# Transformer layer with chunked and differential attention, convolutional FFN and embedding gate

A Trainium2 kernel in raw Bass, and a series of changes to it. Each change is traced through the code, then its result is given.

The kernel runs one transformer layer as five engine programs in a `Block`, ordered only by semaphores. PE projects and scores into PSUM, with operands kept as high and low float32r parts and multiplied by the three products of `SPLIT3`; ACT makes high parts by copies and DVE makes low parts by subtractions. In the differential-attention rounds, `n` runs over 32 tiles: PE scores into banks 1 to 4, DVE adds the bias and finds extremes, ACT takes exponentials, and PE turns the result into bank 5 onward. gpsimd normalises each output into `y_t`, PE turns it into the columns that `y_bank` names, and ACT and DVE split it into `mix_dst`. Later loops finish the output projection and apply the feed-forward part and the embedding gate.

## The inputs

The reference program's inputs, by name, type and shape:

~~~text
x: float32 [1, 1024, 1024]
p: float32 [1, 1, 1024, 256]
w_in: float32 [1, 1024, 2304]
w_out: float32 [1, 1024, 1024]
sinks: float32 [1, 8]
lambda_q: float32 [1, 2, 64]
lambda_k: float32 [1, 2, 64]
subln_gain: float32 [1, 128]
rel_bias: float32 [32, 12]
norm_mix: float32 [1, 1024]
norm_ffn: float32 [1, 1024]
norm_ple: float32 [1, 1024]
w_ffn_in: float32 [1, 1024, 5632]
conv_w: float32 [1, 3, 2816]
conv_b: float32 [1, 2816]
w_ffn_out: float32 [1, 2816, 1024]
w_ple: float32 [1, 256, 1024]
w_ple_gate: float32 [1, 1024, 1024]
norm_final: float32 [1024]
~~~

## The kernel

This version passes the check below. Parts that the changes do not touch are left out, as marked.

~~~python
import math
from contextlib import ExitStack
import numpy as np
import concourse.bass as bass
from concourse import mybir
F32 = mybir.dt.float32
F32R = mybir.dt.float32r
ALU = mybir.AluOpType
ACT = mybir.ActivationFunctionType
AX = mybir.AxisListType
P = 128
D = 1024
SEQ = 1024
KD = D // P
NT = SEQ // P
CHUNK = 64
NCH = SEQ // CHUNK
HD = 64
AH, AKV, BH = 8, 2, 4
NB, MAXD = 32, 128
DFF = 2816
NF = DFF // P
DPLE = 256
KP = DPLE // P
EPS = 1e-6
LAMBDA_INIT = 0.8 - 0.6 * math.exp(-0.3 * 0)
Q_SCALE = HD ** -0.5
QA0, KA0, VA0 = 0, 512, 640
QB0, KB0, VB0 = 768, 1280, 1792
HALF = 512
REL0 = 255
NREL = 384
FAR_BUCKET = NB // 2 - 1
LOWEST = -3.0e38
HIGHEST = 3.0e38
MASKED = 1e30
SPLIT3 = ((0, 0), (0, 1), (1, 0))
def bucket_one_hot():
    rel = np.arange(NREL) - REL0
    nb = NB // 2
    n = np.abs(rel)
    exact = nb // 2
    nf = np.maximum(n, 1).astype(np.float32)
    large = exact + (np.log(nf / np.float32(exact)) / np.float32(math.log(MAXD / exact))
                     * np.float32(nb - exact)).astype(np.int32)
    large = np.minimum(large, nb - 1)
    bucket = np.where(rel > 0, nb, 0) + np.where(n < exact, n, large)
    return (bucket[None, :] == np.arange(NB)[:, None]).astype(np.float32)
def build(nc, x, p, w_in, w_out, sinks, lambda_q, lambda_k, subln_gain, rel_bias, norm_mix, norm_ffn,
# ... lines 50 to 55 left out
    def sb(stack, name, shape, dt=F32):
        return stack.enter_context(nc.sbuf_tensor(name, shape, dt))
    sems = {}
    def sem(name):
        sems[name] = ctx.enter_context(nc.semaphore(name))
        return sems[name]
# ... lines 62 to 65 left out
    ps = ctx.enter_context(nc.psum_tensor("ps", [P, 8, HALF], F32))
# ... lines 67 to 102 left out
    V_CUT = 3 * P
# ... lines 104 to 115 left out
    def wo(k, part):
        if k < 2:
            return act_t[:, part, 2 + k, :]
        at = {4: (0, 1), 5: (2, 3), 6: (4, 5), 2: (11, 12), 3: (13, 14), 7: (8, 15)}[k][part] * D
        return wbuf[:, at:at + D]
# ... lines 121 to 137 left out
    S = type("S", (), sems)
    def ring(name, n):
        return [ctx.enter_context(nc.semaphore(f"{name}{k}")) for k in range(n)]
# ... lines 141 to 151 left out
    NTILE = len(tiles)
    NUNIT = 2 * NTILE
    FIRST_UNITS = 7
    w_count = np.cumsum([16 * len(t) for t in tiles]).tolist()
    NA, NBS = 2 * NT, BH * NT
    POOL_SPLITS = 6
    HALVES = 2 * (NUNIT - FIRST_UNITS)
    def a_fill(n):
        return n if n < NA + 2 else None
    def b_fill(n):
        return NA + 2 + n if n < HALVES - NA - 2 else None
    def turned_with(n):
        if n % NT == 0:
            return ()
        ms = (n - 5, n - 4) if n % NT == 1 else (n - 4,)
        return tuple(m for m in ms if 0 <= m < NBS)
    def y_bank(n, m):
        at = 5 * HALF + P * ((n - 1) % NT + 1 if n <= NBS else 0) + P * (m - turned_with(n)[0])
        return psf[:, at:at + P]
    C_ROWS = 2
    C_FROM = 22
    VIA_DRAM = 2 * NT
    def c_units(n):
        if n < C_FROM:
            return ()
        if n < NBS:
            return (n - C_FROM,)
        first = NBS - C_FROM + 2 * (n - NBS)
        return tuple(c for c in (first, first + 1) if c < 2 * NT)
    def c_bank(c):
        return c % 2 if c > NBS - C_FROM else 0
    O_ROWS = (4, 5, 6, 2, 3, 7)
    WO_ORDER = (0, 1) + O_ROWS
    WO_SPLITS = {20: (0,), 21: (1,), 25: (2,), 26: (3,), NBS: (4,), NBS + 2: (5,), NBS + 3: (6,)}
    def mix_dst(m, part):
        hh, i = m // NT, m % NT
        if m < VIA_DRAM:
            return mst[:, m % 2, part, 0:P]
        return act_t[:, part, 4 + hh, i * P:(i + 1) * P]
    def e_a(n):
        return e_t[:, n % 3 // 2, n % 3 % 2, HALF:2 * HALF]
    def first_key(n, c):
        return HD if n % NT == 0 and c == 0 else 0
    def tile_dst(j, half, part):
        sl = slice(HALF * half, HALF * (half + 1))
        if j == 0:
            return k_a[:, part, sl]
        st, u = (j - 1) // 2, (j - 1) % 2
        if st < 2:
            return q_a[:, st, part, NCH // 2 * half:NCH // 2 * (half + 1), u, :]
        return qk[:, st % 2, u, part, sl]
    def unit_src(u):
        src = ps[:, unit_bank(u), :]
        return src.rearrange("p (c q) -> p c q", q=CHUNK) if 1 <= u // 2 <= 4 else src
    def unit_scale(j):
        if j == 0 or (j > 4 and j % 2 == 0):
            return None
        return Q_SCALE if j <= 4 else -Q_SCALE
    def far_view(w):
        return psf[:, HALF:5 * HALF].rearrange("p (m x) -> p m x", m=2)[:, :, 0:w]
    def unit_bank(u):
        return u % 2 if u < FIRST_UNITS else 0
    w_in_v = w_in.rearrange("(k p) n -> p k n", p=P)
    w_fi = w_ffn_in.rearrange("(k p) n -> p k n", p=P)
    def row(v, n):
        return bass.AP(v.tensor, v.offset, [[0, P], [1, n]])
    def bits(ap):
        return ap.bitcast(F32)
    block = ctx.enter_context(nc.Block())
    @block.sync
    def _(sp):
        sp.dma_start(x_in[:, 0, :], x[0:P, :]).then_inc(x_loaded[0], 16)
        sp.dma_start(g_mix[:, :], row(norm_mix, D)).then_inc(S.gain_in, 16)
        def load_v(r):
            c = VB0 + P * r if r < 4 else VA0
            if r == 4:
                sp.wait_ge(S.wv_lo, 1)
            sp.dma_start(raws[r], w_in_v[:, :, c:c + P]).then_inc(wv_loaded[r], 16)
# ... lines 230 to 244 left out
        def load_w(j):
            if j == 0:
                sp.wait_ge(S.wv_lo, 3)
            else:
                sp.wait_ge(S.w_lo, j)
            at = 0
            for c, n in tiles[j]:
                sp.dma_start(w_raw[:, :, at:at + n], w_in_v[:, :, c:c + n]).then_inc(S.w_loaded, 16)
                at += n
        for t in range(2, NT):
# ... lines 255 to 293 left out
        def mix_a_back(kt, done):
            g, st = kt // 2, kt % 2
            for l in range(2):
                for e in range(2):
                    at = P * (2 * g + e)
                    sp.dma_start(bits(act_t[HD * e:HD * e + HD, l, kt, :]).rearrange("d (t q) -> d t q", q=P),
                                 mix_a[st * NT:(st + 1) * NT, :, l, at:at + P].rearrange("t d q -> d t q")
                                 ).then_inc(done, 16)
        def mix_b_back(hh, done):
            for l in range(2):
                sp.dma_start(bits(act_t[:, l, 4 + hh, :]).rearrange("d (i q) -> d i q", q=P),
                             mix_b[hh * NT:(hh + 1) * NT, :, l, :].rearrange("i d q -> d i q")).then_inc(done, 16)
        def residual(t):
            sp.dma_start(h[:, t, :], x[t * P:(t + 1) * P, :]).then_inc(x_again[t], 16)
        def load_wo(j):
            k = WO_ORDER[j]
            if j >= 3:
                sp.wait_ge(S.wo_lo, j - 2)
            sp.dma_start(raw[:, j % 3, :], w_out[k * P:(k + 1) * P, :]).then_inc(raw_loaded[j % 3], 16)
        for n in range(VIA_DRAM):
            sp.wait_ge(S.b_ylo, n + 1)
            sp.dma_start(mix_b[n], bits(mst[:, n % 2])).then_inc(b_stored[n % 2], 16)
            if n in (0, 4):
                load_w(11 + n // 4)
            if n == 10:
                sp.wait_ge(S.a_pv, NA)
                sp.wait_ge(S.a_stored, 16 * NA)
                for j in range(3):
                    load_wo(j)
        sp.wait_ge(S.unit_done, NUNIT)
        mix_a_back(0, S.mix_c)
        mix_a_back(1, S.mix_c)
        sp.wait_ge(S.w_lo, NTILE)
        residual(0)
        residual(1)
        sp.wait_ge(b_stored[0], 16 * (VIA_DRAM // 2))
        sp.wait_ge(b_stored[1], 16 * (VIA_DRAM // 2))
        mix_b_back(0, S.mix_45)
        mix_b_back(1, S.mix_45)
# ... lines 333 to 340 left out
        sp.dma_start(g_ffn[:, :], row(norm_ffn, D)).then_inc(S.gffn_in, 16)
        def load_in(f, at):
            sp.dma_start(raw[:, 0, :].rearrange("p (k n) -> p k n", k=KD), at(w_fi, f)).then_inc(S.rin, 16)
            sp.dma_start(raw[:, 1, :].rearrange("p (k n) -> p k n", k=KD), at(w_fi, f, NF)).then_inc(S.rin, 16)
        def cols_at(w, f, skip=0):
            return w[:, :, bass.ds((f + skip) * P, P)]
# ... lines 347 to 354 left out
        def load_g(r):
            src = w_ple_gate[r * P:(r + 1) * P, :] if r < KD else w_ple[(r - KD) * P:(r - KD + 1) * P, :]
            sp.dma_start(raw[:, (KD + r) % 3, :], src).then_inc(raw_loaded[(KD + r) % 3], 16)
# ... lines 358 to 380 left out
        sp.wait_ge(S.o_stored, 16 * NT)
        sp.wait_ge(b_stored[0], 16 * (VIA_DRAM // 2))
        sp.wait_ge(b_stored[1], 16 * (VIA_DRAM // 2))
    @block.gpsimd
    def _(pool):
        nc.gpsimd.memset(ident[:, :], 0.0).then_inc(S.pool_self, 1)
        nc.gpsimd.memset(stat[:, 63:64], -0.5).then_inc(S.pool_self, 1)
        pool.wait_ge(S.pool_self, 2)
        nc.gpsimd.affine_select(out=ident[:, :], in_=ident[:, :], compare_op=ALU.not_equal, fill=1.0, base=0,
                                pattern=[[-1, P]], channel_multiplier=1).then_inc(S.ident_ready, 1)
        def power(src, dst, ready, done, n):
            pool.wait_ge(ready, n + 1)
            nc.gpsimd.tensor_tensor(dst, src, stat[:, 63:64], ALU.pow).then_inc(done, 1)
        for t in range(NT):
            power(stat[:, t:t + 1], stat[:, 8 + t:9 + t], S.ms0, S.pow0, t)
        chain = [2]
        def link(ins):
            chain[0] += 1
            ins.then_inc(S.pool_self, 1)
            pool.wait_ge(S.pool_self, chain[0])
        for n in range(NBS):
            o, st = o_t[:, :], 16 + 3 * (n % 2)
            pool.wait_ge(S.b_part, n + 1)
            if n >= 1:
                pool.wait_ge(S.b_y, n)
            nc.gpsimd.tensor_tensor(o, o_sb[:, 0, :], o_sb[:, 1, :], ALU.add).then_inc(S.b_sum, 1)
            pool.wait_ge(S.b_sq, n + 1)
            link(nc.gpsimd.tensor_scalar(stat[:, st + 1:st + 2], stat[:, st:st + 1], 1.0 / P, EPS, ALU.mult, ALU.add))
            link(nc.gpsimd.tensor_tensor(stat[:, st + 2:st + 3], stat[:, st + 1:st + 2], stat[:, 63:64], ALU.pow))
            if n == 0:
                pool.wait_ge(S.consts_scaled, 1)
            link(nc.gpsimd.tensor_scalar(o, o, stat[:, st + 2:st + 3], None, ALU.mult))
            if n >= 2:
                pool.wait_ge(S.b_yturned, n - 1)
            nc.gpsimd.tensor_tensor(y_t[n % 2], o, g_sub[:, :], ALU.mult).then_inc(S.b_y, 1)
        for t in range(NT):
            power(stat[:, t:t + 1], stat[:, 8 + t:9 + t], S.ms1, S.pow1, t)
# ... lines 418 to 429 left out
    def _(act):
        def copy(dst, src, done, scale=1.0):
            nc.scalar.activation(dst, src, ACT.Copy, scale=scale).then_inc(done, 1)
        def square(src, junk, acc, done):
            nc.scalar.activation(junk, src, ACT.Square, accum_out=acc).then_inc(done, 1)
        def split_v(r):
            act.wait_ge(wv_loaded[r], 16)
            copy(wv[:, 0, :, P * r:P * r + P], raws[r], S.wv_hi)
        def split_w(j):
            act.wait_ge(S.w_loaded, w_count[j])
            if j == 1:
                act.wait_ge(S.vproj, NT)
            if j >= 2:
                act.wait_ge(S.unit_done, 2 * (j - 1))
            copy(w_sl[:, j % 2, 0], w_raw[:, :, :], S.w_hi)
        for t in range(NT + 2):
            if t < NT:
# ... lines 447 to 452 left out
            if t == 0:
                for r in range(4):
                    split_v(r)
                act.wait_ge(S.cols_t, 1)
                copy(cols[:, :], ps[:, 7, 0:4 * NF], S.act_self)
                act.wait_ge(S.brow_t, 1)
                copy(brow[:, :], ps[0:AH + BH, 6, 0:NREL], S.brow_ready)
            if t == 1:
                split_v(4)
            if t == 5:
                split_w(0)
            if 1 <= t <= NT:
                act.wait_ge(S.tr0, t)
                b = 2 * ((t - 1) % 2)
                copy(act_t[:, 0, :, (t - 1) * P:t * P], ps[:, b:b + 2, :].rearrange("p b (k n) -> p (b k) n", k=4),
                     S.xhi0)
            if t >= 2:
# ... lines 470 to 473 left out
                nc.scalar.activation(v_b[:, u, 3, 0:P], ps[:, 6 + u % 2, 0:P], ACT.Copy)
                copy(v_a[:, u, 0, :], ps[:, 6 + u % 2, P:2 * P], S.vhi)
        def unit_hi(u):
            j, half = u // 2, u % 2
            act.wait_ge(S.unit_done, u + 1)
            copy(tile_dst(j, half, 0), unit_src(u), S.unit_hi, unit_scale(j) or 1.0)
        split_w(1)
        act.wait_ge(S.consts_ready, 1)
# ... lines 482 to 487 left out
        def after_unit(u):
            if u % 2 == 1 and next_w[0] < NTILE:
                split_w(next_w[0])
                next_w[0] += 1
        def b_exps(n):
            pr, w = n % 2, P * (n % NT + 1)
            o = 32 + 16 * pr
            if n >= 2:
                act.wait_ge(S.b_diff, n - 1)
                act.wait_ge(S.b_turned, n - 1)
            for m in range(2):
                at = HALF * (1 + 2 * m)
                act.wait_ge(S.b_max, 2 * n + m + 1)
                nc.scalar.activation(e_t[:, pr, m, 0:w], psf[:, at:at + w], ACT.Exp, scale=-1.0,
                                     bias=small[:, o + 2 + m:o + 3 + m],
                                     accum_out=small[:, o + 8 + m:o + 9 + m]).then_inc(S.b_exp, 1)
        def wo_hi(x):
            act.wait_ge(raw_loaded[x % 3], 16 * (x // 3 + 1))
            if x == 0:
                act.wait_ge(S.unit_done, NUNIT)
            if x == 2:
                act.wait_ge(S.b_scores, 2 * (NBS - NT))
            if x == 4:
                act.wait_ge(S.b_scores, 2 * NBS)
            if x == 5:
                act.wait_ge(S.b_pv, NBS)
            copy(wo(WO_ORDER[x], 0), raw[:, x % 3, :], S.wo_hi)
        def fill_hi(part):
            if part is not None and part % 2 == 1:
                unit_hi(FIRST_UNITS + part // 2)
                after_unit(FIRST_UNITS + part // 2)
        for n in range(NA + 3):
            o = 32 * (n % 2)
            if n >= 3:
                m = n - 3
                act.wait_ge(S.a_pv, m + 1)
                if m >= 1:
                    act.wait_ge(S.a_stored, 16 * m)
                copy(mst_a[0:HD, 0, :], ps[0:HD, 6 + m % 2, :], S.a_ohi)
            if 2 <= n <= NA + 1:
                m = n - 2
                act.wait_ge(S.a_turned, m + 1)
                copy(a_t[:, 0, 0:HALF], ps[:, 5, :], S.a_thi)
            if n < NA:
                act.wait_ge(S.a_logits, n + 1)
                for j in range(4):
                    k0 = first_key(n, j % 2)
                    ex = e_a(n)[:, P * j + k0:P * (j + 1)]
                    nc.scalar.activation(ex, ex, ACT.Exp, bias=small[:, o + 4 + j:o + 5 + j],
                                         accum_out=small[:, o + 12 + j:o + 13 + j])
                nc.scalar.activation(small[:, o + 16:o + 20], small[:, o + 8:o + 12], ACT.Exp).then_inc(S.a_exp, 1)
            fill_hi(a_fill(n))
            if NA <= n < NA + 2:
                b_exps(n - NA)
        def pending_w(n):
            part = b_fill(n - 1) if n >= 1 else None
            if part is not None and part % 2 == 1:
                after_unit(FIRST_UNITS + part // 2)
        for n in range(NBS + 5):
            if 2 <= n <= NBS + 1:
                act.wait_ge(S.b_turned, n - 1)
            for m in turned_with(n - 1):
                act.wait_ge(S.b_yturned, turned_with(n - 1)[-1] + 1)
                if 2 <= m < VIA_DRAM:
                    act.wait_ge(b_stored[m % 2], 16 * (m // 2))
                if m == VIA_DRAM:
                    act.wait_ge(S.unit_done, NUNIT)
                copy(mix_dst(m, 0), y_bank(n - 1, m), S.b_yhi)
            if 2 <= n <= NBS + 1:
                m = n - 2
                w = P * (m % NT + 1)
                act.wait_ge(S.b_turned, m + 1)
                if m >= 1:
                    act.wait_ge(S.b_pv, m)
                if m == 4:
                    act.wait_ge(S.a_stored, 16 * NA)
                copy(a_t[:, 0, 0:w], psf[:, 5 * HALF:5 * HALF + w], S.b_thi)
            if 3 <= n <= NBS + 2:
                m = n - 3
                act.wait_ge(S.b_pv, m + 1)
                if m >= 1:
                    act.wait_ge(S.b_sq, m)
                act.wait_ge(S.b_diff, m + 1)
                col = 32 + 16 * (m % 2) + 12
                nc.scalar.activation(o_sb[:, :, :], ps[:, 7, 0:2 * P].rearrange("p (a q) -> p a q", a=2), ACT.Copy,
                                     scale=small[:, col:col + 1]).then_inc(S.b_part, 1)
            pending_w(n)
            if 2 <= n < NBS:
                b_exps(n)
            part = b_fill(n)
            if part is not None and part % 2 == 1:
                unit_hi(FIRST_UNITS + part // 2)
            if 3 <= n <= NBS + 2:
                m = n - 3
                act.wait_ge(S.b_sum, m + 1)
                square(o_t[:, :], sq_out, stat[:, 16 + 3 * (m % 2):17 + 3 * (m % 2)], S.b_sq)
            for x in WO_SPLITS.get(n, ()):
                wo_hi(x)
        def f_split_hi(f, s, first=False, last=False):
            if not last:
                act.wait_ge(S.rin, 32 * f + 32)
            if not first:
                act.wait_ge(S.rout, 16 * f)
            for j in range(3):
                if (first and j == 2) or (last and j < 2):
                    continue
                ins = nc.scalar.activation(wf[:, 1 - s, 0, j, :], raw[:, j, :], ACT.Copy)
            ins.then_inc(S.f_hi, 1)
        wo_hi(KD - 1)
        for t in range(NT + 1):
# ... lines 598 to 604 left out
            if t >= 1:
                act.wait_ge(S.tr1, t)
                b = 4 + 2 * ((t - 1) % 2)
                copy(act_t[:, 0, :, (t - 1) * P:t * P], ps[:, b:b + 2, :].rearrange("p b (k n) -> p (b k) n", k=4),
                     S.xhi1)
        def wg_split(r):
            act.wait_ge(raw_loaded[(KD + r) % 3], 16 * ((KD + r) // 3 + 1))
            if r == KD:
                act.wait_ge(S.f_out, 2 * NT * (NF - 1))
            dst = act_t[:, 0, r, :] if r < KD else wp[:, 0, r - KD, :]
            copy(dst, raw[:, (KD + r) % 3, :], S.wg_hi)
        def f_act(f, s, last=False):
            act.wait_ge(S.f_in, f + 1)
            copy(a_buf[:, 2:2 + SEQ], ps[:, 0:2, :].rearrange("p b n -> p (b n)"), S.a_copied)
            if last:
                wg_split(0)
                wg_split(1)
                wg_split(2)
            act.wait_ge(S.conv_done, f + 1)
            nc.scalar.activation(gel[:, :], conv[:, :], ACT.Gelu).then_inc(S.gelu_done, 1)
            act.wait_ge(S.u_ready, f + 1)
            copy(ut[:, s, 0, :], conv[:, :], S.u_hi)
        act.wait_ge(S.oproj, NT)
        f_split_hi(1, 1)
# ... lines 629 to 642 left out
        def ple_norm(t):
            act.wait_ge(S.h_add, 2 * NT * (NF - 1) + 2 * (t + 1))
            if t >= 1:
                act.wait_ge(S.tr2, t)
            square(h[:, t, :], xs[:, 0, :], stat[:, 56 + t % 2:57 + t % 2], S.sq2)
        def ple_hi(t):
            act.wait_ge(S.tr2, t + 1)
            if t >= 2:
                act.wait_ge(S.pp_done, t - 1)
            else:
                act.wait_ge(S.f_out, 2 * NT * (NF - 1 + t))
            nc.scalar.activation(ut[:, t % 2, 0, :], ps[:, 0:2, :].rearrange("p b n -> p (b n)"), ACT.Copy)
            copy(pt[:, t % 2, 0, :], ps[:, 2, 0:DPLE], S.xhi2)
        for r in range(3, 5):
            wg_split(r)
# ... lines 658 to 676 left out
    def _(dve):
        self_n = [0]
        def link(ins):
            self_n[0] += 1
            ins.then_inc(S.dve_self, 1)
            dve.wait_ge(S.dve_self, self_n[0])
        def low(dst, src, hi, done, scale=None):
            if scale is None:
                ins = nc.vector.tensor_tensor(dst, src, hi.bitcast(F32), ALU.subtract)
            else:
                ins = nc.vector.scalar_tensor_tensor(out=dst, in0=src, scalar=scale, in1=hi.bitcast(F32),
                                                     op0=ALU.mult, op1=ALU.subtract)
            if done is not None:
                ins.then_inc(done, 1)
            return ins
        def mean_eps(src, dst, width, done):
            nc.vector.tensor_scalar(dst, src, 1.0 / width, EPS, ALU.mult, ALU.add).then_inc(done, 1)
        def split_v(r):
            dve.wait_ge(S.wv_hi, r + 1)
            dst = wv[:, :, :, P * r:P * r + P]
            low(dst[:, 1], raws[r], dst[:, 0], S.wv_lo)
        def split_w(j):
            dve.wait_ge(S.w_hi, j + 1)
            low(w_sl[:, j % 2, 1], w_raw[:, :, :], w_sl[:, j % 2, 0], S.w_lo)
# ... lines 701 to 737 left out
        for j in range(2):
            nc.vector.reduce_sum(lamt[:, j:j + 1], lqk[:, j], AX.X)
        for e in range(2):
            rows = slice(HD * e, HD * e + HD)
            link(nc.vector.tensor_copy(
                sinkt[rows, 0:4].rearrange("p (s g) -> p s g", s=2),
                sink_row[rows, :].rearrange("p (g s e) -> p s g e", g=2, s=2)[:, :, :, e]))
        nc.vector.tensor_scalar(sinkt[:, 4:8], sinkt[:, 0:4], -1.0, None, ALU.mult).then_inc(S.consts_ready, 1)
        def unit_lo(u):
            j, half = u // 2, u % 2
            dve.wait_ge(S.unit_hi, u + 1)
            low(tile_dst(j, half, 1), unit_src(u), tile_dst(j, half, 0), S.unit_lo,
                unit_scale(j))
# ... lines 751 to 756 left out
        def after_unit(u):
            if u % 2 == 1 and next_w[0] < NTILE:
                split_w(next_w[0])
                next_w[0] += 1
        dve.wait_ge(S.act_self, 2)
        link(nc.vector.tensor_tensor(lamt[:, 4:5], lamt[:, 3:4], lamt[:, 2:3], ALU.subtract))
        link(nc.vector.tensor_scalar(lamt[:, 5:6], lamt[:, 4:5], -LAMBDA_INIT, None, ALU.add))
        dve.wait_ge(S.bias_in, 16 * (BH + 8 + 1))
        link(nc.vector.tensor_scalar(g_sub[:, :], g_sub[:, :], 1.0 - LAMBDA_INIT, None, ALU.mult))
        for hb in range(BH):
            ins = nc.vector.tensor_scalar(bias_b[:, hb, :], bias_b[:, hb, :], farc[:, hb:hb + 1], -1.0,
                                          ALU.subtract, ALU.mult)
        link(ins)
        nc.vector.memset(bias_b[0:HD, :, P + HD:2 * P], MASKED).then_inc(S.consts_scaled, 1)
        dve.wait_ge(S.consts_scaled, 1)
        def b_diffs(m):
            q = m % 2
            w = P * (m % NT + 1)
            o = 32 + 16 * q
            dve.wait_ge(S.b_exp, 2 * m + 2)
            if m >= 2:
                dve.wait_ge(S.b_part, m - 1)
            link(nc.vector.reciprocal(small[:, o + 12:o + 14], small[:, o + 8:o + 10]))
            link(nc.vector.scalar_tensor_tensor(out=small[:, o + 14:o + 15], in0=small[:, o + 13:o + 14],
                                                scalar=lamt[:, 5:6], in1=small[:, o + 8:o + 9], op0=ALU.mult,
                                                op1=ALU.mult))
            nc.vector.scalar_tensor_tensor(out=e_t[:, q, 0, 0:w], in0=e_t[:, q, 1, 0:w],
                                           scalar=small[:, o + 14:o + 15], in1=e_t[:, q, 0, 0:w],
                                           op0=ALU.mult, op1=ALU.add).then_inc(S.b_diff, 1)
        def b_logits(n):
            hb, i, pr = n // NT, n % NT, n % 2
            w = P * (i + 1)
            nw = min(w, 2 * P)
            o = 32 + 16 * pr
            for m in range(2):
                at = HALF * (1 + 2 * m)
                dve.wait_ge(S.b_scores, 2 * n + m + 1)
                if w > nw:
                    link(nc.vector.tensor_reduce(small[:, o + m:o + m + 1], psf[:, at:at + w - nw], axis=AX.X, op=ALU.min))
                near = psf[:, at + w - nw:at + w]
                nc.vector.tensor_tensor_reduce(
                    out=near, in0=near, in1=bias_b[:, hb, 2 * P - nw:2 * P], scale=1.0,
                    scalar=small[:, o + m:o + m + 1] if w > nw else HIGHEST, op0=ALU.add, op1=ALU.min,
                    accum_out=small[:, o + 2 + m:o + 3 + m]).then_inc(S.b_max, 1)
        def wo_low(x):
            dve.wait_ge(S.wo_hi, x + 1)
            low(wo(WO_ORDER[x], 1), raw[:, x % 3, :], wo(WO_ORDER[x], 0), S.wo_lo)
        def c_add(c):
            sl = slice(HALF * (c % 2), HALF * (c % 2 + 1))
            dve.wait_ge(x_again[c // 2], 16)
            dve.wait_ge(S.c_done, c + 1)
            nc.vector.tensor_tensor(h[:, c // 2, sl], ps[:, c_bank(c), :], h[:, c // 2, sl], ALU.add).then_inc(S.c_added, 1)
        def fill_lo(part):
            if part is not None and part % 2 == 1:
                unit_lo(FIRST_UNITS + part // 2)
                after_unit(FIRST_UNITS + part // 2)
        for n in range(NA + 3):
            if n < NA:
                s = n // NT
                o = 32 * (n % 2)
                dve.wait_ge(S.a_scores, n + 1)
                if n >= 3:
                    dve.wait_ge(S.a_turned, n - 2)
                for j in range(4):
                    g, c = j // 2, j % 2
                    k0 = first_key(n, c)
                    ins = nc.vector.tensor_tensor_reduce(
                        out=e_a(n)[:, P * j + k0:P * (j + 1)],
                        in0=ps[:, 1 + 2 * (n % 2) + g, P * c + k0:P * (c + 1)],
                        in1=bias_a[:, s, g, k0:P], scale=1.0, scalar=LOWEST, op0=ALU.add, op1=ALU.max,
                        accum_out=small[:, o + j:o + j + 1])
                    if k0:
                        nc.vector.memset(e_a(n)[:, P * j:P * j + k0], 0.0)
                link(ins)
                sink = [sinkt[:, 4 * x + 2 * s:4 * x + 2 * s + 2].unsqueeze(2).to_broadcast([P, 2, 2]) for x in range(2)]
                mx, neg, dif = (small[:, o + 4 * x:o + 4 * x + 4].rearrange("p (g c) -> p g c", g=2) for x in range(3))
                link(nc.vector.scalar_tensor_tensor(out=neg, in0=mx, scalar=-1.0, in1=sink[1], op0=ALU.mult,
                                                    op1=ALU.min))
                nc.vector.tensor_tensor(dif, neg, sink[0], ALU.add).then_inc(S.a_logits, 1)
            if n >= 3:
# ... lines 837 to 842 left out
                low(a_t[:, 1, 0:HALF], ps[:, 5, :], a_t[:, 0, 0:HALF], S.a_tlo)
            if 1 <= n <= NA:
                m = n - 1
                o = 32 * (m % 2)
                dve.wait_ge(S.a_exp, m + 1)
                link(nc.vector.tensor_tensor(small[:, o + 20:o + 24], small[:, o + 12:o + 16], small[:, o + 16:o + 20],
                                             ALU.add))
                link(nc.vector.reciprocal(small[:, o + 24:o + 28], small[:, o + 20:o + 24]))
                ex = e_a(m).rearrange("p (j k) -> p j k", j=4)
                nc.vector.tensor_tensor(ex, ex, small[:, o + 24:o + 28].unsqueeze(2).to_broadcast([P, 4, P]),
                                        ALU.mult).then_inc(S.a_probs, 1)
            fill_lo(a_fill(n))
            if n == NA:
                b_logits(0)
            if n == NA + 1:
                b_diffs(0)
                b_logits(1)
        def pending_w(n):
            part = b_fill(n - 1) if n >= 1 else None
            if part is not None and part % 2 == 1:
                after_unit(FIRST_UNITS + part // 2)
        for n in range(NBS + 5):
            if 2 <= n <= NBS:
                b_diffs(n - 1)
            if 2 <= n <= NBS + 1:
                m = n - 2
                w = P * (m % NT + 1)
                dve.wait_ge(S.b_thi, m + 1)
                low(a_t[:, 1, 0:w], psf[:, 5 * HALF:5 * HALF + w], a_t[:, 0, 0:w], S.b_tlo)
            for m in turned_with(n - 1):
                dve.wait_ge(S.b_yhi, turned_with(n - 1)[-1] + 1)
                low(mix_dst(m, 1), y_bank(n - 1, m), mix_dst(m, 0), S.b_ylo)
            if 2 <= n < NBS:
                b_logits(n)
            pending_w(n)
            part = b_fill(n)
            if part is not None and part % 2 == 1:
                unit_lo(FIRST_UNITS + part // 2)
            for c in c_units(n):
                c_add(c)
            for x in WO_SPLITS.get(n, ()):
                wo_low(x)
        def f_split_lo(f, s, first=False, last=False):
            dve.wait_ge(S.f_hi, f + 1)
            for j in range(3):
                if (first and j == 2) or (last and j < 2):
                    continue
                ins = low(wf[:, 1 - s, 1, j, :], raw[:, j, :], wf[:, 1 - s, 0, j, :], None)
            ins.then_inc(S.f_lo, 1)
        wo_low(KD - 1)
        dve.wait_ge(S.gffn_in, 16)
        for t in range(NT + 1):
            if t < NT:
                b = 2 * (t % 2)
                dve.wait_ge(S.oproj, t + 1)
                nc.vector.tensor_tensor(h[:, t, :], ps[:, b:b + 2, :].rearrange("p b n -> p (b n)"), h[:, t, :],
                                        ALU.add).then_inc(S.h_mid, 1)
                dve.wait_ge(S.sq1, t + 1)
                mean_eps(stat[:, 56 + t % 2:57 + t % 2], stat[:, t:t + 1], D, S.ms1)
                dve.wait_ge(S.pow1, t + 1)
                nc.vector.scalar_tensor_tensor(out=xs[:, t % 2, :], in0=h[:, t, :], scalar=stat[:, 8 + t:9 + t],
# ... lines 904 to 916 left out
            def tap(j):
                return cols[:, bass.ds(f + NF * j, 1)]
# ... lines 919 to 939 left out
        def f_adds(f, g0=0, g1=2 * NT):
            for g in range(g0, g1):
                t, half = g // 2, g % 2
                sl = slice(HALF * half, HALF * half + HALF)
                dve.wait_ge(S.f_out, 2 * NT * f + (g + 1))
                nc.vector.tensor_tensor(h[:, t, sl], ps[:, 4 + g % 4, :], h[:, t, sl], ALU.add).then_inc(S.h_add, 1)
# ... lines 946 to 948 left out
        with dve.Fori(0, (NF - 4) // 2) as i:
            for d in range(2):
# ... lines 951 to 953 left out
                f_split_lo(f + 2, (1 + d) % 2)
        at = [0]
        def adds(count):
            f_adds(NF - 2, at[0], at[0] + count)
            at[0] += count
        for f in range(NF - 3, NF):
            if f < NF - 1:
                f_adds(f - 1)
                f_dve(f, f % 2)
            else:
                adds(3)
                f_dve(f, f % 2, adds)
                adds(2 * NT - at[0])
            if f + 2 <= NF:
                f_split_lo(f + 2, f % 2, last=f + 2 == NF)
        def ple_norm(t):
            dve.wait_ge(S.sq2, t + 1)
            mean_eps(stat[:, 56 + t % 2:57 + t % 2], stat[:, 20 + t:21 + t], D, S.ms2)
            dve.wait_ge(S.pow2, t + 1)
            nc.vector.scalar_tensor_tensor(out=xs[:, 0, :], in0=h[:, t, :], scalar=stat[:, 28 + t:29 + t],
                                           in1=g_ple[:, :], op0=ALU.mult, op1=ALU.mult).then_inc(S.xs2_ready, 1)
        def ple_lo(t):
            dve.wait_ge(S.xhi2, t + 1)
            low(ut[:, t % 2, 1, :], ps[:, 0:2, :].rearrange("p b n -> p (b n)"), ut[:, t % 2, 0, :], None)
            low(pt[:, t % 2, 1, :], ps[:, 2, 0:DPLE], pt[:, t % 2, 0, :], S.xlo2)
# ... lines 979 to 988 left out
        for t in range(NT + 1):
# ... lines 990 to 1007 left out
            if t + 1 < NT:
                ple_lo(t + 1)
    @block.tensor
    def _(pe):
        def mm(dst, lhs, rhs, start, stop):
            return nc.tensor.matmul(dst, lhs, rhs, start=start, stop=stop)
        pe.wait_ge(S.ident_ready, 1)
        pe.wait_ge(S.cols_in, 32)
        nc.tensor.transpose(ps[:, 7, 0:4 * NF], prow[0:4 * NF, :], ident[0:4 * NF, 0:4 * NF]).then_inc(S.cols_t, 1)
        pe.wait_ge(S.onehot_in, 32)
        mm(ps[0:AH + BH, 6, 0:NREL], relb[:, :], oneh[:, :], True, True).then_inc(S.brow_t, 1)
        def turn8(src, bank, done):
            for k in range(KD):
                ins = nc.tensor.transpose(psf[:, bank * HALF + k * P:bank * HALF + (k + 1) * P],
                                          src[:, k * P:(k + 1) * P], ident[:, :])
            ins.then_inc(done, 1)
# ... lines 1024 to 1045 left out
        def unit(u, part=None):
# ... lines 1047 to 1061 left out
            if part != 0:
                ins.then_inc(S.unit_done, 1)
        def c_unit(c):
            t, half = c // 2, c % 2
            if c == 0:
                pe.wait_ge(S.wo_lo, C_ROWS)
                pe.wait_ge(S.mix_c, 16 * 4 * C_ROWS)
                pe.wait_ge(S.unit_lo, NUNIT)
            elif c == NBS - C_FROM + 1:
                pe.wait_ge(S.b_exp, 2 * NBS)
            else:
# ... lines 1073 to 1078 left out
        def a_out(m, g, c):
            return ps[0:HD, 6 + m % 2, 2 * P * g:2 * P * (g + 1)].rearrange("d (e c q) -> d e c q", e=2, c=2)[:, :, c, :]
# ... lines 1081 to 1084 left out
        def b_score(n):
# ... lines 1086 to 1093 left out
            for kc in range(0, w, HALF):
                ke = min(w, kc + HALF)
                for z, (a, b) in enumerate(SPLIT3):
                    for m in range(2):
                        rows = slice(HD * m, HD * m + HD)
                        at = HALF * (1 + 2 * m)
                        ins = mm(psf[:, at + kc:at + ke], qk[rows, hb % 2, 0, a, i * P:(i + 1) * P],
                                 qk[rows, hb % 2, 1, b, kc:ke], z == 0, z == 2)
                        if ke == w and z == 2:
                            ins.then_inc(S.b_scores, 1)
        for n in range(NA + 3):
            if n < NA:
# ... lines 1106 to 1120 left out
            if n >= 3:
# ... lines 1122 to 1127 left out
                for g in range(2):
                    for c in range(2):
                        at = P * (2 * g + c)
                        if first_key(m, c):
                            kr, vt = slice(HD, P), NT
                        else:
                            kr, vt = slice(0, P), (m % NT if c else NT + m % NT)
                        for z, (a, b) in enumerate(SPLIT3):
                            ins = mm(a_out(m, g, c), v_a[kr, vt, a, HD * g:HD * g + HD],
                                     a_t[kr, b, at:at + P], z == 0, z == 2)
                ins.then_inc(S.a_pv, 1)
            if 2 <= n <= NA + 1:
                m = n - 2
                pe.wait_ge(S.a_probs, m + 1)
                if m >= 1:
                    pe.wait_ge(S.a_tlo, m)
                for j in range(4):
                    ins = nc.tensor.transpose(ps[:, 5, P * j:P * (j + 1)], e_a(m)[:, P * j:P * (j + 1)],
                                              ident[:, :])
                ins.then_inc(S.a_turned, 1)
            if NA <= n < NA + 2:
                b_score(n - NA)
            if a_fill(n) is not None:
                unit(FIRST_UNITS + a_fill(n) // 2, a_fill(n) % 2)
        for n in range(NBS + 4):
            if 2 <= n < NBS:
                b_score(n)
            if b_fill(n) is not None:
                unit(FIRST_UNITS + b_fill(n) // 2, b_fill(n) % 2)
            for c in c_units(n):
                c_unit(c)
            if 2 <= n <= NBS + 1:
                pe.wait_ge(S.b_tlo, n - 1)
            for y in turned_with(n - 1):
                pe.wait_ge(S.b_ylo, y + 1)
            for y in turned_with(n):
                pe.wait_ge(S.b_y, y + 1)
                nc.tensor.transpose(y_bank(n, y), y_t[y % 2], ident[:, :]).then_inc(S.b_yturned, 1)
            if 1 <= n <= NBS:
                m = n - 1
                nk = m % NT + 1
                pe.wait_ge(S.b_diff, m + 1)
                for k in range(nk):
                    ins = nc.tensor.transpose(psf[:, 5 * HALF + k * P:5 * HALF + (k + 1) * P],
                                              e_t[:, m % 2, 0, k * P:(k + 1) * P], ident[:, :])
                ins.then_inc(S.b_turned, 1)
            if 2 <= n <= NBS + 1:
                m = n - 2
                hb, nk = m // NT, m % NT + 1
                if m == 0:
                    pe.wait_ge(S.a_olo, NA)
                pe.wait_ge(S.b_tlo, m + 1)
                if m >= 1:
                    pe.wait_ge(S.b_part, m)
                for k in range(nk):
                    mm(ps[:, 7, 0:2 * P], a_t[:, 0, k * P:(k + 1) * P], v_b[:, k, hb, :], k == 0, False)
                    ins = mm(ps[:, 7, 0:P], a_t[:, 1, k * P:(k + 1) * P], v_b[:, k, hb, 0:P], False, k == nk - 1)
                ins.then_inc(S.b_pv, 1)
        def f_share(f, s, j, half):
            for k in range(KD):
                for n, (a, b) in enumerate(SPLIT3):
                    ins = mm(ps[:, 2 * j + half, :], wf[:, 1 - s, a, j, k * P:(k + 1) * P],
                             act_t[:, b, k, HALF * half:HALF * (half + 1)],
                             k == 0 and n == 0, k == KD - 1 and n == 2)
            return ins
        def f_in(f, s):
            pe.wait_ge(S.f_lo, f + 1)
            for j in range(2):
                pe.wait_ge((S.a_copied, S.u_ready)[j], f)
                for half in range(2):
                    ins = f_share(f, s, j, half)
            ins.then_inc(S.f_in, 1)
        pe.wait_ge(S.c_added, 2 * NT)
        pe.wait_ge(S.b_ylo, NBS)
        pe.wait_ge(S.mix_45, 16 * 4)
        def oproj(t, rows):
            for k in rows:
# ... lines 1205 to 1215 left out
        for t in range(NT + 1):
            if t == 0:
                oproj(0, O_ROWS[:3])
                oproj(1, O_ROWS[:3])
                oproj(0, O_ROWS[3:])
            elif t == 1:
                oproj(1, O_ROWS[3:])
            elif t < NT:
                pe.wait_ge(S.h_mid, t - 1)
                oproj(t, O_ROWS)
# ... lines 1226 to 1248 left out
        def ple_turn(t):
            pe.wait_ge(S.xs2_ready, t + 1)
            pe.wait_ge(p_loaded[t % 2], 16 * (t // 2 + 1))
            if t >= 1:
                pe.wait_ge(S.xlo2, t)
            for k in range(KP):
                nc.tensor.transpose(ps[:, 2, k * P:(k + 1) * P], p_in[:, t % 2, k * P:(k + 1) * P], ident[:, :])
            turn8(xs[:, 0, :], 0, S.tr2)
        pe.wait_ge(S.h_mid, NT)
# ... lines 1258 to 1272 left out
        for t in range(NT):
# ... lines 1274 to 1278 left out
            for k in range(KD):
                if t == 0 and k < POOL_SPLITS:
                    pe.wait_ge(S.wg_lo, k + 1)
                elif t == 0:
                    pe.wait_ge(S.wg_low, k + 1 - POOL_SPLITS)
                for n, (a, b) in enumerate(SPLIT3):
# ... lines 1285 to 1303 left out
_INS = ['x', 'p', 'w_in', 'w_out', 'sinks', 'lambda_q', 'lambda_k', 'subln_gain', 'rel_bias', 'norm_mix',
        'norm_ffn', 'norm_ple', 'w_ffn_in', 'conv_w', 'conv_b', 'w_ffn_out', 'w_ple', 'w_ple_gate', 'norm_final']
def kernel(**inputs):
# ... lines 1307 to 1310 left out
    for name in _INS:
        a = np.ascontiguousarray(inputs[name])
        if name == 'p':
            a = a[0, 0]
        elif name not in ('rel_bias', 'norm_final'):
            a = a[0]
        arrays[f"in_{name}"] = np.ascontiguousarray(a)
        args.append(nc.dram_tensor(f"in_{name}", a.shape, F32, kind="ExternalInput").ap())
    oh = bucket_one_hot()
    arrays["in_onehot"] = oh
    args.append(nc.dram_tensor("in_onehot", oh.shape, F32, kind="ExternalInput").ap())
    args.append(nc.dram_tensor("out_0", (SEQ, D), F32, kind="ExternalOutput").ap())
    args.append(nc.dram_tensor("bias_rows", (AH + BH, P, NREL), F32).ap())
    args.append(nc.dram_tensor("mix_a", (2 * NT, HD, 2, HALF), F32).ap())
    args.append(nc.dram_tensor("mix_b", (BH * NT, P, 2, P), F32).ap())
# ... lines 1326 to 1329 left out
~~~

## The check

Each version is built for the chip and then run in the instruction-level simulator with its race detector on. The run must end, and the outputs must be finite and agree with the reference within bounds. A version can fail by a data race (a PSUM bank conflict among them), a semaphore race, a deadlock, NaN or inf, wrong values, a read of memory that it has not written, or a refusal by the build. The simulator fills memory that was never written with NaN and refuses most reads of bytes that still belong to an earlier tile.

## Change 1, to the kernel above

~~~diff
--- before.py
+++ after.py
@@ -547,7 +547,7 @@
             if 2 <= n <= NBS + 1:
                 act.wait_ge(S.b_turned, n - 1)
             for m in turned_with(n - 1):
-                act.wait_ge(S.b_yturned, turned_with(n - 1)[-1] + 1)
+                act.wait_ge(S.b_yturned, m + 1)
                 if 2 <= m < VIA_DRAM:
                     act.wait_ge(b_stored[m % 2], 16 * (m // 2))
                 if m == VIA_DRAM:
@@ -870,7 +870,7 @@
                 dve.wait_ge(S.b_thi, m + 1)
                 low(a_t[:, 1, 0:w], psf[:, 5 * HALF:5 * HALF + w], a_t[:, 0, 0:w], S.b_tlo)
             for m in turned_with(n - 1):
-                dve.wait_ge(S.b_yhi, turned_with(n - 1)[-1] + 1)
+                dve.wait_ge(S.b_yhi, m + 1)
                 low(mix_dst(m, 1), y_bank(n - 1, m), mix_dst(m, 0), S.b_ylo)
             if 2 <= n < NBS:
                 b_logits(n)
~~~

In the y-tile loops, ACT's wait on `b_yturned` and DVE's wait on `b_yhi` now ask for `m + 1`, the tile's own count, instead of the last tile of `turned_with(n - 1)`. Two things are to be checked: whether PE's transpose of a pair's second tile stays clear of ACT's copy of the first from the same bank, and whether ACT's second copy stays clear of DVE's first `low`.

`turned_with` returns two tiles for n = 9, 17, 25 and 33. For n = 33, past `NBS`, `y_bank` puts tile 28 in columns 0 to 127 of bank 5 and tile 29 in columns 128 to 255. PE transposes tile 28, waits for `b_y` 30, then transposes tile 29. ACT copies tile 28 in its round 34 once `b_yturned` is 29. For the earlier pairs `act.wait_ge(S.b_turned, n - 1)` heads the round and counts transposes that PE issues after both y tiles. That line stands under `2 <= n <= NBS + 1`, so round 34 lacks it. ACT may read bank 5 while PE writes tile 29 there, which the Trainium skill's "PSUM — Partial Sum Buffer" calls a collision even on disjoint columns.

At the second place, DVE's round 34 also lacks its `b_thi` wait, and `b_yhi` 29 precedes ACT's copy of tile 29. Both engines can read bank 5 together. This second fault is met later, because DVE's `low` needs the copy already unordered against PE.

Verdict: it fails with a data race.

Result: the version failed with a data race.

~~~text
PsumBankConflict: PSUM bank conflict (core 0): Activation READ(ps) and the earlier PE WRITE(ps) both use PSUM bank 5, partitions 0-31, and nothing orders them: the earlier instruction is PE instruction #2340 and engine Activation is only synchronized with PE instructions through #2339. Two engines may not access one 2048-byte PSUM bank within the same 32-partition quadrant at the same time, reads included and whether or not their bytes overlap (here partitions 0-127 on PE and 0-127 on Activation): the bank is one single-ported RAM per partition and the hardware does not arbitrate. On trn2 the NEFF runs to completion and NRT reports TRAINIUM_NC_ERROR_TYPE_PSUM_COLLISION (NRT_EXEC_COMPLETED_WITH_ERR, code 1004), a colliding read can return corrupted data and a colliding Activation or DVE write is mostly dropped; measured for every pairing of a PE write, an Activation read or write and a DVE read or write in one block, clean across quadrants and across banks. Order the two with a semaphore wait, or put them on different banks. (neuron-cc's scheduler fences such pairs, in a pass concourse does not run; Tile serializes the accesses to each PSUM bank.)
[cut]
~~~

## Change 2, to the kernel above

~~~diff
--- before.py
+++ after.py
@@ -1171,6 +1171,12 @@
                     ins = nc.tensor.transpose(psf[:, 5 * HALF + k * P:5 * HALF + (k + 1) * P],
                                               e_t[:, m % 2, 0, k * P:(k + 1) * P], ident[:, :])
                 ins.then_inc(S.b_turned, 1)
+            elif n >= 1:
+                for y in turned_with(n - 1):
+                    pe.wait_ge(S.b_ylo, y + 1)
+            for y in turned_with(n):
+                pe.wait_ge(S.b_y, y + 1)
+                nc.tensor.transpose(y_bank(n, y), y_t[y % 2], ident[:, :]).then_inc(S.b_yturned, 1)
             if 2 <= n <= NBS + 1:
                 m = n - 2
                 hb, nk = m // NT, m % NT + 1
~~~

PE gains, after the `b_turned` increment, a second loop transposing the tiles of `turned_with(n)` with `b_yturned` increments, plus `b_ylo` waits when `n` exceeds `NBS`; the earlier loop stays. Two things are to be checked: whether a `b_yturned` count still identifies the tile ACT and gpsimd wait for, and whether the later writes to `y_bank` stay clear of ACT's and DVE's reads of that bank.

Each tile of `turned_with(n)` now raises `b_yturned` twice in its round. Tiles 0 to 3 are turned in rounds 4 to 7, so the count is 8 after round 7. gpsimd's iteration 6 waits for 5 to learn that tile 4 has left `y_t[0]`, but `turned_with(8)` is empty and tile 4 is first turned in round 9. The count no longer names its tile.

For `y_bank`, the first round with a tile is 4. PE transposes y tile 0 to 5 * 512 + 4 * 128, the start of bank 6, making `b_yturned` 1. It turns `e_t` tile 3, making `b_turned` 4, and then transposes y tile 0 to the same columns again. ACT's round 5 waits for `b_turned` 4 and `b_yturned` 1, and both counts are raised before that second transpose. ACT's copy can therefore read bank 6 while PE writes it, a collision on the same partitions.

The gpsimd fault comes later: its iteration 6 needs `b_part` 7, which ACT raises in round 9.

Verdict: it fails with a data race.

Result: the version failed with a data race.

~~~text
PsumBankConflict: PSUM bank conflict (core 0): Activation READ(ps) and the earlier PE WRITE(ps) both use PSUM bank 6, partitions 0-31, and nothing orders them: the earlier instruction is PE instruction #1396 and engine Activation is only synchronized with PE instructions through #1395. Two engines may not access one 2048-byte PSUM bank within the same 32-partition quadrant at the same time, reads included and whether or not their bytes overlap (here partitions 0-127 on PE and 0-127 on Activation): the bank is one single-ported RAM per partition and the hardware does not arbitrate. On trn2 the NEFF runs to completion and NRT reports TRAINIUM_NC_ERROR_TYPE_PSUM_COLLISION (NRT_EXEC_COMPLETED_WITH_ERR, code 1004), a colliding read can return corrupted data and a colliding Activation or DVE write is mostly dropped; measured for every pairing of a PE write, an Activation read or write and a DVE read or write in one block, clean across quadrants and across banks. Order the two with a semaphore wait, or put them on different banks. (neuron-cc's scheduler fences such pairs, in a pass concourse does not run; Tile serializes the accesses to each PSUM bank.)
[cut]
~~~

## Change 3, to the kernel above

~~~diff
--- before.py
+++ after.py
@@ -788,11 +788,12 @@
             w = P * (i + 1)
             nw = min(w, 2 * P)
             o = 32 + 16 * pr
+            if w > nw:
+                dve.wait_ge(S.b_scores, 2 * n + 2)
+                link(nc.vector.tensor_reduce(small[:, o:o + 2], far_view(w - nw), axis=AX.X, op=ALU.min))
             for m in range(2):
                 at = HALF * (1 + 2 * m)
                 dve.wait_ge(S.b_scores, 2 * n + m + 1)
-                if w > nw:
-                    link(nc.vector.tensor_reduce(small[:, o + m:o + m + 1], psf[:, at:at + w - nw], axis=AX.X, op=ALU.min))
                 near = psf[:, at + w - nw:at + w]
                 nc.vector.tensor_tensor_reduce(
                     out=near, in0=near, in1=bias_b[:, hb, 2 * P - nw:2 * P], scale=1.0,
~~~

In `b_logits`, the two per-map `tensor_reduce` calls over the far columns become one over `far_view(w - nw)`, writing `small[:, o:o + 2]` after a wait for `2 * n + 2` on `b_scores`. Two things are to be checked: whether `far_view` yields each map's far columns in the order the loop reads the minima, and whether PE reaches that count without needing `b_max` from this call.

`far_view` takes `psf[:, HALF:5 * HALF]`, 2048 columns in banks 1 to 4, and splits them into two maps of 1024. Map m starts at 512 + 1024 * m, which equals `at = HALF * (1 + 2 * m)`, and the slice keeps the first w - nw columns, at most 768. The reduction runs over the innermost axis, so the two results fill `small[:, o:o + 2]` in map order, where the loop reads `small[:, o + m:o + m + 1]`. `link` makes DVE wait on `dve_self` before that scalar read, one of the remedies that the Trainium skill's "VectorE: DVE Perf Modes" gives for a `tensor_reduce` statistic read stale by the next DVE instruction.

In `b_score` the two increments come at z = 2 of the last `kc`: the m = 0 matmul raises `b_scores` to 2 * n + 1, and the next matmul, m = 1, raises it to 2 * n + 2. The loop has no wait between them, so whatever lets PE reach the first count lets it reach the second without `b_max` from this call. At that count both maps are written, so the reduction reads finished banks, and ACT's exponentials of this tile wait for `b_max`, which DVE raises after the reduction.

Verdict: it passes the check.

Result: the version passed the check.
